# A change to a kernel

A Trainium2 kernel in raw Bass. Each change is traced through the code before it is run; then its result is given, and at the end why.

## The inputs

From the reference program:

~~~python
D_MODEL = 2048
BATCH = 1
SEQ = 256
DEPTH = 1
D_CONV = D_MODEL // 2
CONV_GROUPS = 16
CONV_WIDTH = 3
D_ATTN = D_MODEL - D_CONV
N_HEADS = 8
HEAD_DIM = D_ATTN // N_HEADS
D_MIX = D_CONV + D_ATTN
D_IN = 4 * D_CONV + 4 * D_ATTN
MOBA_BLOCK = 256
MOBA_TOPK = 3
Q_CHUNK = 64
EPS = 1e-6
CONV_WIDTH_2 = D_MODEL // 2
CONV_KERNEL = 31
SSM_WIDTH = D_MODEL // 2
SSM_GROUP = 16
SSM_GROUPS = SSM_WIDTH // SSM_GROUP
SSM_STATE = 64
N_BRANCHES = 2
IN_WIDTH = 2 * CONV_WIDTH_2 + SSM_WIDTH + N_BRANCHES * D_MODEL
PEER_HEADS = 8
PEER_KEYS = 128
PEER_EXPERTS = PEER_KEYS * PEER_KEYS
PEER_QDIM = 256
PEER_HALF = PEER_QDIM // 2
PEER_TOPK = 16
PEER_TOKEN_BLOCK = 128
RMS_EPS = 1e-6
LN_EPS = 1e-5
DT_MIN = 1e-3
DT_MAX = 1e-1
_drawn_inputs = setup_inputs
def setup_inputs(seed=0):
    out = dict(first_inputs(seed))
    for name, value in second_inputs(seed + 1).items():
        if name != "x":
            out[name + "_2"] = value
    return out
def setup_inputs(seed=0):
    import zlib
    import numpy as np
    out = dict(_drawn_inputs(seed))
    spreads = {}
    factors = {'norm_mix_2': 3.772,
     'b_gate_2': 26.162,
     'conv_b_dw_2': 13.373,
     'conv_ln_g_2': 13.105,
     'conv_ln_b_2': 24.348,
     'ssm_a_re_2': 64.0,
     'ssm_a_im_2': 19.653,
     'ssm_log_dt_2': 20.602,
     'ssm_b_re_2': 31.662,
     'ssm_b_im_2': 31.44,
     'ssm_c_re_2': 32.6,
     'ssm_c_im_2': 30.749,
     'norm_final_2': 20.167,
     'norm_ffn_2': 13.841}
    for name, (base, spread) in spreads.items():
        noise = np.random.default_rng([zlib.crc32(name.encode()), seed]).standard_normal(out[name].shape)
        drawn = base * np.exp(spread * noise) if base else spread * noise
        out[name] = __import__('jax').numpy.asarray(drawn.astype(out[name].dtype))
    for name, factor in factors.items():
        out[name] = (out[name] * factor).astype(out[name].dtype)
    return out
~~~

## The kernel

This version passes the check below. Parts that the changes do not touch are left out, as marked.

~~~python
from contextlib import ExitStack, contextmanager
import concourse.bass as bass
import concourse.mybir as mybir
F32 = mybir.dt.float32
F32R = mybir.dt.float32r
I32 = mybir.dt.int32
U32 = mybir.dt.uint32
ALU = mybir.AluOpType
ACT = mybir.ActivationFunctionType
AX_X = mybir.AxisListType.X
P = 128
T = 256
TT = T // P
D = 2048
KD = D // P
HALF = D // 2
KH = HALF // P
# ... lines 18 to 21 left out
GROUPS, STATE, GCH = 64, 64, 16
PAIRS = GROUPS // 2
HPAIRS = PAIRS // 2
CHUNK = 16
CHUNKS = T // CHUNK
TAPS2 = 31
PEER_H, PEER_K, KEYS = 8, 16, 128
# ... lines 29 to 31 left out
PICKS = PEER_H * PEER_K
# ... lines 33 to 43 left out
ROW = [row_of(s) for s in range(4 * PICKS)]
USES = [ROW[:s].count(ROW[s]) for s in range(4 * PICKS)]
# ... lines 46 to 50 left out
PSLOTS = 2
# ... lines 52 to 99 left out
class Chain:
    def __init__(self, eng, sem):
        self.eng, self.sem, self.n, self.base = eng, sem, 0, 0
    def step(self, ins):
        ins.then_inc(self.sem, 1)
        self.n += 1
    def wait(self, but=0):
        self.eng.wait_ge(self.sem, self.base + (self.n - but))
    def do(self, ins):
        self.step(ins)
        self.wait()
    @contextmanager
    def loop(self, start, end, steps):
        before = self.n
# ... lines 114 to 118 left out
def build(nc, d):
    ctx = ExitStack()
    with ctx:
        def sb(name, shape, dt=F32):
            return ctx.enter_context(nc.sbuf_tensor(name, shape, dt))
        def sem(name):
            return ctx.enter_context(nc.semaphore(name))
# ... lines 126 to 135 left out
        scan_ws = sb("scan_ws", [P, 3584])
        ident = sb("ident", [P, P])
        ones = sb("ones", [P, P])
        lam_f = sb("lam_f", [P, 4, PAIRS])
        small = sb("small", [P, 64])
        ps = ctx.enter_context(nc.psum_tensor("ps", [P, 8, 512], F32))
        norm_ws, params = scan_ws[:, 0:2048], scan_ws[:, 3072:3584]
        powers = scan_ws[:, 2048:3072].rearrange("p (c j r) -> p c j r", c=2, j=CHUNK)
        minus_im = scan_ws[:, 512:1024].rearrange("p (j r) -> p j r", j=CHUNK)
        crossed = scan_ws[:, 512:3584].rearrange("p (c x) -> p c x", c=2)[:, :, 0:CHUNK * PAIRS].rearrange("p c (j r) -> p c j r", j=CHUNK)
        slots_f = slots[:, :, :].rearrange("p a b -> p (a b)")
        x_f = x_t[:, :, :].rearrange("p a b -> p (a b)")
        op_a, op_b = opnd[:, 0], opnd[:, 1]
        o_low, o_high = o_parts[:, 0], o_parts[:, 1]
        normed_in = slots[:, 24:40, :]
        ln_rstd = norm_ws[:, 256:512]
        skip_diag = norm_ws[:, 0:512].rearrange("p (a b) -> p a b", a=4)
        def conv_out(t, n=1):
            return slots[:, 56 + t:56 + t + n, :] if t < KH else op_b[:, t:t + n, :]
        def slot(s, n=1):
            if isinstance(s, int):
                return slots_f[:, s * T:(s + n) * T]
            return slots_f[:, bass.ds(s * T, n * T)]
        sdev, rstd = norm_ws[:, 0:512], norm_ws[:, 512:1024]
        sq_acc = norm_ws[:, 256:512]
# ... lines 161 to 167 stand in the diff
        att_s, att_p, att_pt = work[:, 1024:1408], work[:, 1408:1792], work[:, 1792:2176]
        b_nat = work[:, 2176:3200].rearrange("p (c r h) -> p c r h", c=2, r=PAIRS)
        mask = work[:, 3200:3584]
        b_diag = work[:, 4096:6144].rearrange("p (c r h) -> p c r h", c=2, r=PAIRS)
        xs = work[:, :].rearrange("p (j c r k) -> p j c r k", j=CHUNK, c=2, r=HPAIRS)
        h_tok = work[:, 0:4096].rearrange("p (a b) -> p a b", a=TT)
        y_tok = work[:, 4096:8192].rearrange("p (a b) -> p a b", a=TT)
        ssm_raw = slots_f[:, 56 * T:56 * T + 3 * PAIRS].rearrange("p (a b) -> p a b", a=3)
        ssm_tmp = slots_f[:, 58 * T:58 * T + 10 * PAIRS].rearrange("p (a b) -> p a b", a=10)
        x_sq = work[:, 0:4 * T].rearrange("p (a b) -> p a b", a=4)
        bt = slots_f[:, 56 * T:64 * T].rearrange("p (c a b) -> p c a b", c=2, a=KH)
        ct = slots_f[:, 48 * T:56 * T].rearrange("p (c a b) -> p c a b", c=2, a=KH)
        subt = slots_f[:, SUBT0 * T:(SUBT0 + 8) * T].rearrange("p (a b) -> p a b", a=16)
        key_s = x_f.rearrange("p (t a b) -> p t a b", t=TT, a=16)
        diag = x_f[:, 0:2048].rearrange("p (a b) -> p a b", a=16)
        gain_b = x_f[:, 2048:4096]
        tk = slots_f[:, TOPK0 * T:64 * T]
        tk_s, tk_if = tk[:, 0:256], tk[:, 256:512]
        tk_iu = tk[:, 512:768].bitcast(U32)
        tk_cand, tk_best = tk[:, 768:1024], tk[:, 1024:1152]
        tk_pos, tk_hi, tk_lo = (tk[:, 1152 + 128 * n:1280 + 128 * n].bitcast(U32) for n in range(3))
        tk_hif, tk_lof, tk_e1, tk_e2 = (tk[:, 1536 + 128 * n:1664 + 128 * n] for n in range(4))
        picks = tk[:, 2048:2304].bitcast(U32)
        gates, dots, pick_w = tk[:, 2304:2560], tk[:, 2560:2816], tk[:, 2816:3072]
        iota16 = tk[:, 3072:3088]
        zero_row = tk[:, 3088:3600]
        onehot = norm_ws[:, :]
# ... lines 195 to 201 left out
        ps_v = ps[:, 0:4, :]
        ps_bu = [ps[:, bank, :] for bank in (4, 5, 6, 7)]
        x_in = [sem(f"x_in{g}") for g in range(4)]
        raw_landed = [sem(f"raw_landed{b}") for b in range(NSLAB)]
        params_in, ssm_in, b_in, c_in, subk_in, gain_in = (sem(n) for n in ("params_in", "ssm_in", "b_in", "c_in", "subk_in", "gain_in"))
        consts_ready, mask_ready, c_signed = sem("consts_ready"), sem("mask_ready"), sem("c_signed")
        consts_set, mask_set = sem("consts_set"), sem("mask_set")
        eps_ready = sem("eps_ready")
        x_paired, x_squared = sem("x_paired"), sem("x_squared")
        proj_done, proj_freed = sem("proj_done"), sem("proj_freed")
        w_high_ready, w_low_ready = sem("w_high_ready"), sem("w_low_ready")
        o_high_ready, o_low_ready = sem("o_high_ready"), sem("o_low_ready")
        misc_done, misc_freed = sem("misc_done"), sem("misc_freed")
        bu_done, bu_freed, cy_done, skip_ready = sem("bu_done"), sem("bu_freed"), sem("cy_done"), sem("skip_ready")
        squared, sq_summed, acc_summed = sem("squared"), sem("sq_summed"), sem("acc_summed")
        rooted, rstd_ready, h_scaled = sem("rooted"), sem("rstd_ready"), sem("h_scaled")
        dve_step = sem("dve_step")
        bdiag_ready, powers_ready = sem("bdiag_ready"), sem("powers_ready")
        head_squared, head_summed, qk_ready, v_copied, v_turned, v_ready = (
            sem(n) for n in ("head_squared", "head_summed", "qk_ready", "v_copied", "v_turned", "v_ready"))
        scores_done, nmax_ready, exp_ready, probs_ready, probs_turned, pt_ready, out_done, out_ready = (
            sem(n) for n in ("scores_done", "nmax_ready", "exp_ready", "probs_ready", "probs_turned", "pt_ready",
                             "out_done", "out_ready"))
        half_read, zc_silu = sem("half_read"), sem("zc_silu")
        za_silu, yconv_raw, y_final = sem("za_silu"), sem("yconv_raw"), sem("y_final")
        scanned, z_ready, conv_done, centred, ln_scaled, conv_act = (
            sem(n) for n in ("scanned", "z_ready", "conv_done", "centred", "ln_scaled", "conv_act"))
        val_gated, merged = sem("val_gated"), sem("merged")
        picks_ready, best_ready, best_exp, dots_ready, gelu_ready, w_ready, diag_ready = (
            sem(n) for n in ("picks_ready", "best_ready", "best_exp", "dots_ready", "gelu_ready", "w_ready", "diag_ready"))
# ... lines 232 to 239 stand in the diff
        M_TOK, M_S = list(range(M_B + 4, M_B + 12)), []
        def tokens_after(n):
            return (8, 9) if n == 1 else (10, 11) if n == 2 else (12, 13) if n == 3 else (14, 15) if n == 5 else ()
        for n in range(16):
            for u in tokens_after(n):
                M_TOK.append(M_B + 4 + len(M_TOK) + len(M_S))
            if n in SCORE_AFTER:
                M_S.append(M_B + 4 + len(M_TOK) + len(M_S))
        block = ctx.enter_context(nc.Block())
        @block.sync
        def _(sp):
            for g in range(4):
                sp.dma_start(x_t[:, 4 * g:4 * g + 4, :], d["x"][:, 4 * g:4 * g + 4, :]).then_inc(x_in[g], 16)
            w_in, w_out, w_in2, w_val, w_gate, w_cv, w_out2, w_q = (d[n] for n in (
                "w_in", "w_out", "w_in_2", "ssm_w_val_2", "ssm_w_gate_2", "conv_w_out_2", "w_out_2", "peer_w_q_2"))
            def load(w, slab, last_tile):
                at = len(slab_ends)
                if at >= NSLAB:
                    sp.wait_ge(proj_done, slab_ends[at - NSLAB])
                sp.dma_start(w_raw[:, at % NSLAB, :], w[slab]).then_inc(raw_landed[at % NSLAB], 16)
                slab_ends.append(last_tile)
            slab_ends = []
            for t in range(32):
                if t == NSLAB:
                    sp.dma_start(b_nat, d["ssm_b"]).then_inc(b_in, 16)
                load(w_in, 4 * KH + t, TILE_IN + t + 1)
            for part in (0, 2, 1, 3):
                for t in range(KH):
                    load(w_in, part * KH + t, TILE_IN + len(slab_ends) + 1)
            for t in range(16):
                load(w_out, t, TILE_OUT + t + 1)
                if t == 8:
                    sp.wait_ge(y_final, 1 + KH)
                    sp.dma_start(ct, d["ssm_c"]).then_inc(c_in, 16)
            for t, (kind, n) in enumerate(BRANCH):
                load(w_in2, BRANCH_SLAB[kind] + n, TILE_IN2 + t + 1)
            for t in range(32):
                load(w_in2, 3 * KH + t, TILE_GATE + t + 1)
            for j in range(8):
                load(w_cv, j, TILE_CV + 2 * j + 2)
            for u in range(8):
                for m, w in enumerate((w_val, w_gate)):
                    load(w, u, TILE_VG + 4 * u + 2 * m + 2)
            for t in range(4):
                load(w_out2, t, TILE_OUT2 + t + 1)
            sp.wait_ge(merged, KD)
            sp.dma_start(subt, d["peer_sub_keys_2"]).then_inc(subk_in, 16)
            for t in range(4, 16):
                load(w_out2, t, TILE_OUT2 + t + 1)
            for t in range(16):
                load(w_q, t, TILE_WQ + t + 1)
# ... lines 291 to 301 stand in the diff
            nc.gpsimd.memset(ones[:, :], 1.0).then_inc(consts_ready, 1)
            pool.wait_ge(consts_set, 1)
            nc.gpsimd.affine_select(out=ident[:, :], in_=ident[:, :], compare_op=ALU.not_equal, fill=1.0, base=0,
                                    pattern=[[-1, P]], channel_multiplier=1).then_inc(consts_ready, 1)
            nc.gpsimd.memset(mask, 0.0).then_inc(mask_set, 1)
            pool.wait_ge(mask_set, 1)
            for lo in (0, 2 * P):
                nc.gpsimd.affine_select(out=mask[:, lo:lo + P], in_=mask[:, lo:lo + P], compare_op=ALU.is_ge,
                                        fill=-3.0e38, base=0, pattern=[[-1, P]],
                                        channel_multiplier=1).then_inc(mask_ready, 1)
            pool.wait_ge(merged, KD)
            nc.gpsimd.iota(iota16, pattern=[[1, 16]], base=0, channel_multiplier=0,
                           allow_small_or_imprecise_dtypes=True).then_inc(zero_ready, 1)
            nc.gpsimd.memset(zero_row, 0.0).then_inc(zero_ready, 1)
            def gather(s, col, table):
                b = ROW[s]
                if USES[s] > 0:
                    pool.wait_ge(row_free[b], USES[s])
                nc.gpsimd.indirect_dma_start(
                    rows[b], None, table, bass.IndirectOffsetOnAxis(ap=picks[:, col:col + 1], axis=0),
                ).then_inc(gathered[b], 16)
            for t in range(TT):
                for v, table in ((0, d["peer_u_2"][0]), (1, d["peer_v_2"][0])):
                    parts = [(*heads, n + 1) for n, heads in enumerate(HEAD_PARTS)] if t == v == 0 \
                        else [(0, PEER_H, len(HEAD_PARTS) + t)]
                    for first, last, ready in parts:
                        pool.wait_ge(picks_ready, ready)
                        for i in range(first * PEER_K, last * PEER_K):
                            s = (2 * t + v) * PICKS + i
# ... lines 331 to 335 left out
                            gather(s, t * PICKS + i, table)
        @block.tensor
        def _(pe):
            slabs = []
            def tile(tile0, t, operand, order=None, ready=None):
# ... lines 341 to 349 left out
                for k in order:
                    if ready is not None:
                        pe.wait_ge(*ready(k))
                    mm = nc.tensor.matmul(ps_p[:, t % PSLOTS, :], w[:, k, :], operand[:, k, :], start=(k == order[0]),
                                          stop=(k == order[-1]))
                mm.then_inc(proj_done, 1)
            def split_product(i, sub=0, kts=KD, order=None, ready=None, place=lambda k: k):
# ... lines 357 to 373 left out
                for k in order:
                    mm = nc.tensor.matmul(out, low[:, k, :], o_high[:, place(k), :], start=False, stop=(k == order[-1]))
                mm.then_inc(proj_done, 1)
            def wide_product(i, order=None, ready=None, place=lambda k: k):
# ... lines 378 to 390 left out
                for k in order:
                    mm = nc.tensor.matmul(out[:, 1, :], low[:, k, :], o_high[:, place(k), :], start=False, stop=(k == order[-1]))
                mm.then_inc(proj_done, 1)
# ... lines 394 to 399 left out
            def sum_square(n, count, q0, r):
# ... lines 401 to 403 left out
                nc.tensor.matmul(ps_n[:, 0:T], ones[:, :], sq[:, n % SQ, :], start=(n == 0),
                                 stop=(n == count - 1), skip_group_check=True).then_inc(sq_summed, 1)
# ... lines 406 to 414 left out
            for n in [*range(0, 8, 2), *range(8, KD)]:
                if n < 8:
                    pe.wait_ge(x_paired, n // 2 + 1)
                elif n < 12:
# ... lines 419 to 421 left out
                nc.tensor.matmul(ps_n[:, 0:T], ones[:, :], sq[:, n % SQ, :] if n < 12 else x_sq[:, n - 12, :], start=(n == 0),
                                 stop=(n == KD - 1), skip_group_check=True).then_inc(sq_summed, 2 if n < 8 else 1)
# ... lines 424 to 455 left out
            for t in range(8):
                wide_product(split_in(56 + t))
                for n in range(4):
                    if t < 2:
                        sum_square(4 * t + n, KH, 16, 10)
                    elif t in (4, 5):
# ... lines 462 to 479 left out
            def ssm_inputs(a):
# ... lines 481 to 483 left out
                for c in range(2):
                    for j in range(4):
                        if c == 0 and a > 0:
                            pe.wait_ge(bu_freed, 4 * (a - 1) + j + 1)
                        mm = nc.tensor.matmul(ps_bu[j][:, c * T:(c + 1) * T], bt[32 * j:32 * j + 32, c, a, :],
                                              slot(SSM0 + a)[32 * j:32 * j + 32, :], start=True, stop=True)
                mm.then_inc(bu_done, 1)
            def ssm_outputs(half):
                pe.wait_ge(scanned, half + 1)
                pe.wait_ge(c_signed, 1)
                for n in range(4):
                    a = 4 * half + n
                    pe.wait_ge(skip_ready, a + 1)
                    nc.tensor.matmul(ps_bu[n][:, 0:T].rearrange("p (j k) -> p j k", j=CHUNK), skip_diag[:, n, :],
                                     slot(SSM0 + a).rearrange("p (k j) -> p j k", j=CHUNK), start=True, stop=False, skip_group_check=True)
                    for c in range(2):
                        for j in range(4):
                            mm = nc.tensor.matmul(ps_bu[n][32 * j:32 * j + 32, 0:T].rearrange("p (j k) -> p j k", j=CHUNK), ct[:, c, a, 32 * j:32 * j + 32],
                                                  xs[:, :, c, 4 * n + j, :], start=False, stop=(c == 1), skip_group_check=True)
                    mm.then_inc(cy_done, 1)
# ... lines 504 to 512 left out
            for t in range(32):
# ... lines 514 to 517 left out
                elif SSM_IN <= t < SSM_IN + 4:
                    ssm_inputs(t - SSM_IN + 4)
                elif t == LN_MEAN:
# ... lines 521 to 523 left out
                    for n in range(KH):
                        mm = nc.tensor.matmul(ps_n[:, 0:T], ones[:, :], slot(CONV0 + n), start=(n == 0), stop=(n == KH - 1))
                    mm.then_inc(centred, 1)
                elif t == LN_VAR:
# ... lines 528 to 544 left out
            def head_scores(h):
                pe.wait_ge(proj_freed, freed(TILE_WQ + 2 * h + 2))
                if h == 0:
                    pe.wait_ge(subk_in, 16)
                bank = misc_bank(M_S[h], False)
                for t in range(TT):
                    for c in range(2):
                        mm = nc.tensor.matmul(bank[:, (2 * t + c) * P:(2 * t + c + 1) * P],
                                              slot(2 * h + c)[:, t * P:(t + 1) * P], subt[:, 2 * h + c, :], start=True, stop=True)
                mm.then_inc(misc_done, 1)
            def tokens(u):
                bank = misc_bank(M_TOK[u], u == 0)
                src, t, g = (x_t, op_b)[u // 8], (u // 4) % 2, u % 4
                for j in range(4):
                    tr = nc.tensor.transpose(bank[:, j * P:(j + 1) * P], src[:, 4 * g + j, t * P:(t + 1) * P], ident[:, :])
                tr.then_inc(misc_done, 1)
            pe.wait_ge(proj_freed, freed(TILE_WQ))
            for u in range(8):
                tokens(u)
            for n in range(16):
                tile(TILE_WQ, n, op_b, ready=(lambda k: (h_scaled, 2 * KD + k + 1)) if n == 0 else None)
                for u in tokens_after(n):
                    tokens(u)
                if n in SCORE_AFTER:
                    head_scores(SCORE_AFTER.index(n))
            pe.wait_ge(zero_ready, 2)
            pe.wait_ge(misc_freed, M_S[-1] + 1)
            for t in range(TT):
                if t > 0:
# ... lines 574 to 592 stand in the diff
                return nc.scalar.activation(dst, src, ACT.Copy)
            act.dma_start(params, d["params"]).then_inc(params_in, 16)
            act.dma_start(ssm_raw, d["ssm_rates"]).then_inc(ssm_in, 16)
            act.wait_ge(eps_ready, 2)
            def split_high(i):
                s = split_slab(i)
                act.wait_ge(raw_landed[s % NSLAB], 16 * (s // NSLAB + 1))
                if i >= NHIGH:
                    act.wait_ge(proj_done, split_tile(i - NHIGH) + 1)
                act_copy(w_high[:, i % NHIGH, :], w_raw[:, s % NSLAB, :]).then_inc(w_high_ready, 1)
            def square(n, q0, src):
                if q0 + n >= SQ:
                    act.wait_ge(sq_summed, q0 if n < SQ else q0 + n - SQ + 1)
                nc.scalar.activation(sq[:, n % SQ, :], src, ACT.Square).then_inc(squared, 1)
            def root(r, q_end, width, eps=eps_c, summed=sq_summed):
                act.wait_ge(summed, q_end)
                if r > 1:
                    act.wait_ge(rstd_ready, r - 1)
                nc.scalar.activation(sdev[:, 0:T], ps_n[:, 0:T], ACT.Sqrt, bias=eps, scale=1.0 / width).then_inc(rooted, 1)
            def half_out(t):
                act.wait_ge(proj_done, TILE_IN + t + 1)
                act_copy(slot(t), ps_w[:, t % PSLOTS, 0, :]).then_inc(half_read, 1)
            def read_out(tile0, n, dst, func=ACT.Copy, **kw):
                act.wait_ge(proj_done, tile0 + (n + 1))
                return nc.scalar.activation(dst, ps_p[:, n % PSLOTS, :], func, **kw).then_inc(proj_freed, 1)
            nc.scalar.activation(small[:, 52:53], eps_c, ACT.Square)
            for n in range(12):
# ... lines 620 to 623 left out
                nc.scalar.activation(sq[:, n % SQ, :], x_t[:, n, :], ACT.Square).then_inc(squared, 1 if n < 11 else 5)
            nc.scalar.activation(small[:, 52:53], eps_c, ACT.Sqrt)
# ... lines 626 to 636 left out
            def head_inputs(head):
                act.wait_ge(sq_summed, KD)
                nc.scalar.activation(sq[:, 0, :], slot(head + Q0), ACT.Square).then_inc(head_squared, 1)
                nc.scalar.activation(sq[:, 1, :], slot(head + K0), ACT.Square).then_inc(head_squared, 1)
                act_copy(att_v, slot(head + V0)).then_inc(v_copied, 1)
            def one_head(head):
# ... lines 643 to 650 left out
                for j, (lo, hi) in enumerate(((0, P), (P, 3 * P))):
                    act.wait_ge(nmax_ready, head + 1)
                    nc.scalar.activation(att_p[:, lo:hi], att_s[:, lo:hi], ACT.Exp, bias=att_nmax[:, j:j + 1],
                                         scale=HEAD_DIM ** -0.5, accum_out=att_sum[:, j:j + 1]).then_inc(exp_ready, 1)
# ... lines 655 to 673 left out
            for t in range(8):
                if t == 4:
                    act.wait_ge(yconv_raw, 1)
                for n in range(4):
                    if t < 2:
                        square(4 * t + n, 16, slot(Q0 + 4 * t + n))
                    elif t in (4, 5):
# ... lines 681 to 687 left out
                if t == 1:
                    root(10, 24, HALF)
                elif t == 2:
                    nc.scalar.activation(slot(ZA0, KH), slot(ZA0, KH), ACT.Silu).then_inc(za_silu, 1)
                elif t == 5:
                    root(11, 32, HALF)
            conv_gate(6)
            half_out(63)
            for k in range(KD):
# ... lines 697 to 699 left out
                elif k >= KH:
# ... lines 701 to 705 left out
                elif k == KH + 3:
                    split_high(SPLIT_OUT + 1)
            def out_squares(tile0, split0, q0, beside=None):
                for n in range(KD):
                    if n == KD - 1:
                        nc.scalar.activation(small[:, 52:53], eps_c, ACT.Sqrt)
# ... lines 712 to 717 left out
            def ssm_matrices(n):
# ... lines 719 to 723 left out
                elif n == 12:
# ... lines 725 to 748 left out
            for t, (kind, n) in enumerate(BRANCH):
# ... lines 750 to 752 left out
                elif t in (SPLIT_AT, SPLIT_AT + 1):
# ... lines 754 to 756 left out
                elif first + 4 <= t < first + 8:
# ... lines 758 to 762 left out
            for t in range(32):
# ... lines 764 to 769 left out
                elif t == SSM_OUT + 1:
                    for a in range(4):
                        ssm_gelu(a)
                elif t == LN_MEAN:
                    act.wait_ge(centred, 1)
                    nc.scalar.activation(sdev[:, 0:T], ps_n[:, 0:T], ACT.Copy, scale=1.0 / HALF).then_inc(rooted, 1)
                elif t == LN_SQUARE:
                    act.wait_ge(centred, 2)
                    for k in range(KH):
                        nc.scalar.activation(slot(LNSQ0 + k), slot(CONV0 + k), ACT.Square).then_inc(squared, 1)
                elif t == LN_VAR:
                    root(14, 56, HALF, ln_eps_c)
                elif t == LN_OUT:
# ... lines 783 to 786 left out
            for t in range(16):
# ... lines 788 to 790 left out
                elif t < 8:
                    skip_matrix(t)
                elif t in (11, 13):
# ... lines 794 to 813 left out
                merged_high(n)
            out_squares(TILE_OUT2, SPLIT_OUT2, 56)
            root(15, 2, D, summed=acc_summed)
            def scores_out(h):
                m = M_S[h]
                act.wait_ge(misc_done, m + 1)
                act_copy(x_f.rearrange("p (t a) -> p t a", t=TT)[:, :, 2 * h * KEYS:2 * (h + 1) * KEYS],
                         ps_m[:, m % 2, :].rearrange("p (t a) -> p t a", t=TT)).then_inc(misc_freed, 1)
            def tokens_out(u):
                act.wait_ge(misc_done, M_TOK[u] + 1)
                dst, t, g = (y_tok, h_tok)[u // 8], (u // 4) % 2, u % 4
                act_copy(dst[:, t, 512 * g:512 * g + 512], ps_m[:, M_TOK[u] % 2, :]).then_inc(misc_freed, 1)
            for u in range(8):
                tokens_out(u)
            for n in range(16):
                read_out(TILE_WQ, n, slot(n))
                for u in tokens_after(n):
                    tokens_out(u)
                if n in SCORE_AFTER:
                    scores_out(SCORE_AFTER.index(n))
            def softmax_exp(t):
                act.wait_ge(best_ready, t + 1)
                nc.scalar.activation(gates[:, t * P:(t + 1) * P], gates[:, t * P:(t + 1) * P], ACT.Exp).then_inc(best_exp, 1)
            softmax_exp(0)
            for t in range(TT):
# ... lines 839 to 854 stand in the diff
        @block.vector
        def _(dve):
            own = Chain(dve, dve_step)
            v = nc.vector
            v.memset(eps_c, EPS).then_inc(eps_ready, 1)
            v.memset(ln_eps_c, LN_EPS).then_inc(eps_ready, 1)
            v.memset(ps_p, 0.0).then_inc(proj_freed, PSLOTS)
            v.memset(ps_o, 0.0).then_inc(out_ready, 1)
            for m in range(4):
                dve.wait_ge(squared, 2 * m + 2)
                a = 2 * m % SQ
                v.tensor_tensor(sq[:, a, :], sq[:, a, :], sq[:, a + 1, :], ALU.add).then_inc(x_paired, 1)
            dve.wait_ge(x_in[3], 16)
            for n in range(4):
                v.tensor_tensor(x_sq[:, n, :], x_t[:, 12 + n, :], x_t[:, 12 + n, :], ALU.mult).then_inc(x_squared, 1)
            dve.wait_ge(params_in, 16)
            def sum_out(t):
                if t < PLAIN:
                    dve.wait_ge(proj_done, TILE_IN + t + 1)
                    v.tensor_copy(slot(t), ps_p[:, t % PSLOTS, :]).then_inc(proj_freed, 1)
                else:
                    dve.wait_ge(half_read, t - PLAIN + 1)
                    v.tensor_tensor(slot(t), slot(t), ps_w[:, t % PSLOTS, 1, :], ALU.add).then_inc(proj_freed, 1)
            def input_tile(t):
                sum_out(t - 2)
# ... lines 880 to 901 left out
            def scal(out, in0, s1, s2, op0, op1):
                own.do(v.tensor_scalar(out, in0, s1, s2, op0, op1))
            def stt(out, in0, s, in1, op0, op1):
                own.do(v.scalar_tensor_tensor(out=out, in0=in0, scalar=s, in1=in1, op0=op0, op1=op1))
            def tt(out, a, b, op):
                own.do(v.tensor_tensor(out, a, b, op))
# ... lines 908 to 917 left out
            def exp_scale(n, r, p, s):
# ... lines 919 to 921 left out
                for half in (r, n):
                    scal(s.bitcast(I32), half, 127.0, 8388608.0, ALU.add, ALU.mult)
# ... lines 924 to 978 left out
            own.do(v.reciprocal(t1, t0))
# ... lines 980 to 995 left out
            while n < CHUNK:
# ... lines 997 to 999 left out
                for c, (p, q, op) in enumerate(((by_re, by_im, ALU.subtract), (by_im, by_re, ALU.add))):
                    own.step(v.tensor_tensor(s0, re, p, ALU.mult))
                    own.do(v.tensor_tensor(s1, im, q, ALU.mult))
                    own.do(v.tensor_tensor(powers[:, c, n:2 * n, :], s0, s1, op))
# ... lines 1004 to 1008 left out
            own.do(v.memset(b_diag, 0.0))
# ... lines 1010 to 1012 left out
            for c, (p, q, op) in enumerate(((f_re, f_im, ALU.subtract), (f_im, f_re, ALU.add))):
                input_tile(LAM_AFTER + 4 + c)
                own.step(v.tensor_tensor(pw3, b_nat[:, 0, :, :], p, ALU.mult))
                own.do(v.tensor_tensor(pw4, b_nat[:, 1, :, :], q, ALU.mult))
                for s in range(2):
                    half = slice(s * STATE, (s + 1) * STATE)
                    own.step(v.tensor_tensor(b_diag[half, c, :, s * GCH:(s + 1) * GCH], pw3[half], pw4[half], op))
                own.wait()
            v.tensor_copy(small[:, 40:41], small[:, 0:1]).then_inc(bdiag_ready, 1)
            for i in range(LAM_AFTER + 6, 25):
                input_tile(i)
            def conv_tap(tap):
                lag = 2 - tap
                for n in range(KH):
# ... lines 1027 to 1030 left out
                    else:
                        ins = v.scalar_tensor_tensor(out=y[:, lag:T], in0=u[:, 0:T - lag], scalar=w, in1=y[:, lag:T],
# ... lines 1033 to 1036 left out
            for head in range(HEADS):
# ... lines 1038 to 1049 left out
                own.do(v.tensor_tensor(att_s, ps_s, mask, ALU.add))
                own.step(v.tensor_reduce(att_max[:, 0:1], att_s[:, 0:P], AX_X, ALU.max))
                own.do(v.tensor_reduce(att_max[:, 1:2], att_s[:, P:3 * P], AX_X, ALU.max))
# ... lines 1053 to 1055 left out
                own.do(v.reciprocal(att_rsum, att_sum))
# ... lines 1057 to 1060 left out
                if head == HEADS - 2:
                    dve.wait_ge(proj_freed, freed(BG0))
                    own.do(v.tensor_tensor(slot(CG0, KH), slot(CG0, KH), slot(HC0, KH), ALU.mult))
                    conv_tap(2)
                elif head == HEADS - 1:
# ... lines 1066 to 1105 left out
            def add_residual(tile0, split0, q0):
                for n in range(KD + 2):
                    if n < KD:
                        dve.wait_ge(proj_done, tile0 + n + 1)
                        own.do(v.tensor_tensor(x_t[:, n, :], x_t[:, n, :], ps_w[:, n % PSLOTS, 0, :], ALU.add))
# ... lines 1111 to 1114 left out
                    elif n > 3:
# ... lines 1116 to 1127 left out
            own.do(v.tensor_scalar(minus_im, powers[:, 1], -1.0, None, ALU.mult))
            prod = [norm_ws[:, 1024 + 512 * n:1536 + 512 * n] for n in range(2)]
            def scan(half):
                dve.wait_ge(bu_freed, 16 * (half + 1))
                pairs = slice(HPAIRS * half, HPAIRS * half + HPAIRS)
                def rotate(here, source, j, width):
                    by_re, by_im = (prod[n][:, 0:2 * HPAIRS * width].rearrange("p (c r k) -> p c r k", c=2, r=HPAIRS) for n in range(2))
                    part = lambda c: source[:, c].unsqueeze(1).broadcast_to([P, 2, HPAIRS, width])
                    power = lambda table: table[:, :, j, pairs].unsqueeze(3).broadcast_to([P, 2, HPAIRS, width])
                    own.wait()
                    own.step(v.tensor_tensor(by_re, part(0), power(powers), ALU.mult))
                    own.step(v.tensor_tensor(by_im, part(1), power(crossed), ALU.mult))
# ... lines 1140 to 1143 left out
                for j in range(1, CHUNK):
                    rotate(xs[:, j], xs[:, j - 1], 0, CHUNKS)
                    if half == 1:
                        beside_scan(j)
                last = xs[:, CHUNK - 1]
                for k in range(1, CHUNKS):
                    rotate(last[:, :, :, k:k + 1], last[:, :, :, k - 1:k], CHUNK - 1, 1)
                for j in range(CHUNK - 1):
                    rotate(xs[:, j, :, :, 1:CHUNKS], last[:, :, :, 0:CHUNKS - 1], j, CHUNKS - 1)
                    if half == 1 and j == 7:
# ... lines 1154 to 1156 left out
                v.tensor_copy(small[:, 41 + half:42 + half], small[:, 0:1]).then_inc(scanned, 1)
# ... lines 1158 to 1174 left out
            def centre():
                dve.wait_ge(rooted, 13)
                acc = slots[:, CONV0:CONV0 + KH, :]
                own.do(v.tensor_tensor(acc, acc, sdev[:, 0:T].unsqueeze(1).broadcast_to([P, KH, T]), ALU.subtract))
                v.tensor_copy(small[:, 46:47], small[:, 0:1]).then_inc(centred, 1)
                v.tensor_copy(small[:, 47:48], small[:, 0:1]).then_inc(rstd_ready, 1)
# ... lines 1181 to 1191 left out
            def beside_scan(j):
                if j in LOW_STEPS:
                    split_low(SPLIT_GATE + 19 + LOW_STEPS.index(j))
                elif j == 5:
                    centre()
                elif j == 10:
                    scale_conv()
            def gate_values(u):
                dve.wait_ge(proj_freed, freed(TILE_VG + 4 * u + 4))
                own.do(v.tensor_tensor(slot(val(u), 2), slot(val(u), 2), slot(val(u) + 2, 2), ALU.mult))
# ... lines 1202 to 1218 left out
            v.tensor_copy(small[:, 43:44], small[:, 0:1]).then_inc(conv_done, 1)
# ... lines 1220 to 1240 left out
            def best16(src, val, idx):
                n = range(len(src))
                for half in range(2):
                    at = slice(8 * half, 8 * half + 8)
# ... lines 1245 to 1249 left out
                    if half == 0:
# ... lines 1251 to 1253 left out
            def head_picks(t, h):
# ... lines 1255 to 1259 left out
                own.do(v.tensor_tensor(tk_cand.rearrange("p (a b) -> p a b", a=16),
# ... lines 1261 to 1263 left out
            def experts(t, first, last):
                own.wait()
                dve.wait_ge(zero_ready, 1)
                n, at = (last - first) * PEER_K, slice(first * PEER_K, last * PEER_K)
                keys = slice(first * 2 * PEER_K, last * 2 * PEER_K)
                own.step(v.tensor_scalar(tk_hi[:, at], tk_pos[:, at], 4, None, ALU.logical_shift_right))
                own.step(v.tensor_scalar(tk_lo[:, at], tk_pos[:, at], 15, None, ALU.bitwise_and))
                own.do(v.tensor_copy(tk_if[:, keys], tk_iu[:, keys]))
                own.step(v.tensor_copy(tk_hif[:, at], tk_hi[:, at]))
                own.do(v.tensor_copy(tk_lof[:, at], tk_lo[:, at]))
                i4 = tk_if[:, keys].rearrange("p (h c k) -> p h c k", h=last - first, c=2)
                hot = onehot[:, 0:n * 16].rearrange("p (n a) -> p n a", a=16)
                hot4 = onehot[:, 0:n * 16].rearrange("p (h k a) -> p h k a", h=last - first, k=PEER_K)
                for c, (pos, e) in enumerate(((tk_hif, tk_e1), (tk_lof, tk_e2))):
                    own.do(v.tensor_tensor(hot, pos[:, at].unsqueeze(2).broadcast_to([P, n, 16]),
                                           iota16.unsqueeze(1).broadcast_to([P, n, 16]), ALU.is_equal))
                    own.do(v.tensor_tensor(hot4, hot4, i4[:, :, c, :].unsqueeze(2).broadcast_to([P, last - first, PEER_K, 16]), ALU.mult))
                    own.do(v.tensor_reduce(e[:, at], hot, AX_X, ALU.add))
                ids = picks[:, t * P + first * PEER_K:t * P + last * PEER_K]
                ins = v.scalar_tensor_tensor(out=ids, in0=tk_e1[:, at], scalar=float(KEYS), in1=tk_e2[:, at], op0=ALU.mult, op1=ALU.add)
                ins.then_inc(picks_ready, 1)
            def softmax(t):
                g, best = (a.rearrange("p (h k) -> p h k", h=PEER_H) for a in (gates[:, t * P:(t + 1) * P], tk_best))
                own.wait()
                v.tensor_tensor(g, best, best[:, :, 0:1].broadcast_to([P, PEER_H, PEER_K]), ALU.subtract).then_inc(best_ready, 1)
                dve.wait_ge(best_exp, t + 1)
                own.do(v.tensor_reduce(head_sum, g, AX_X, ALU.add))
                own.do(v.reciprocal(head_rs, head_sum))
                own.do(v.tensor_tensor(g, g, head_rs.unsqueeze(2).broadcast_to([P, PEER_H, PEER_K]), ALU.mult))
            def dot_row(t, i):
                s = 2 * t * PICKS + i
                b, at = ROW[s], t * P + i
                dve.wait_ge(gathered[b], 16 * (USES[s] + 1))
                v.scalar_tensor_tensor(out=rows[b], in0=rows[b], scalar=1.0, in1=h_tok[:, t, :], op0=ALU.mult,
                                       op1=ALU.mult, accum_out=dots[:, at:at + 1]).then_inc(row_free[b], 1)
            def weigh(t):
                for b in range(ROWS):
                    dve.wait_ge(row_free[b], uses_before(b, (2 * t + 1) * PICKS))
                v.tensor_copy(small[:, 48:49], small[:, 0:1]).then_inc(dots_ready, PICKS)
                dve.wait_ge(gelu_ready, t + 1)
                cols = slice(t * P, (t + 1) * P)
                v.tensor_tensor(pick_w[:, cols], pick_w[:, cols], gates[:, cols], ALU.mult).then_inc(w_ready, 1)
                dve.wait_ge(w_ready, t + 1)
            def add_row(t, i):
                s = (2 * t + 1) * PICKS + i
                b, at = ROW[s], t * P + i
                dve.wait_ge(gathered[b], 16 * (USES[s] + 1))
                v.scalar_tensor_tensor(out=y_tok[:, t, :], in0=rows[b], scalar=pick_w[:, at:at + 1], in1=y_tok[:, t, :],
# ... lines 1312 to 1329 stand in the diff
            for h in range(PEER_H):
                head_picks(0, h)
                for first, last in HEAD_PARTS:
                    if h == last - 1:
                        experts(0, first, last)
                if h < len(DOTS_AFTER):
                    if h == 0:
                        dve.wait_ge(misc_freed, M_TOK[11] + 1)
                    for i in range(done, done + DOTS_AFTER[h]):
                        dot_row(0, i)
                    done += DOTS_AFTER[h]
            softmax(0)
            for i in range(done, PICKS):
                dot_row(0, i)
            weigh(0)
            for i in range(1, PICKS, 2):
                add_row(0, i)
                if i % 8 == 7 and i // 8 < PEER_H:
                    head_picks(1, i // 8)
# ... lines 1349 to 1366 stand in the diff
_IN_SLABS = ("w_in", "w_out", "w_in_2", "conv_w_out_2", "ssm_w_val_2", "ssm_w_gate_2", "w_out_2", "peer_w_q_2")
def in_slabs(w):
    kts = w.shape[0] // P
    n = SLAB // kts
    return w.reshape(kts, P, w.shape[1] // n, n).transpose(2, 1, 0, 3).reshape(-1, P, SLAB)
def by_partition(a):
    return a.reshape(-1, P).T
def turned(inputs, np):
    params = np.zeros((P, 512), np.float32)
    columns = {C_NORM: "norm_gain", C_MIX: "norm_mix_2", C_FFN: "norm_ffn_2", C_COUT: "conv_out_gain", C_AOUT: "attn_out_gain",
               C_CONV: "conv_w", C_QG: "q_norm_gain", C_KG: "k_norm_gain", C_GATE: "b_gate_2", C_CB: "conv_b_dw_2",
               C_LNG: "conv_ln_g_2", C_LNB: "conv_ln_b_2", C_SKIP: "ssm_d_2", C_TAP: "conv_w_dw_2"}
    for c, name in columns.items():
        a = by_partition(inputs[name][0])
        params[:, c:c + a.shape[1]] = a
    def states(a):
        return a.reshape(PAIRS, 2 * STATE).T
    log_dt = np.broadcast_to(inputs["ssm_log_dt_2"][0][:, None], (GROUPS, STATE))
    rates = np.stack([states(a) for a in (inputs["ssm_a_re_2"][0], inputs["ssm_a_im_2"][0], log_dt)], axis=1)
    b = np.stack([inputs[n][0].reshape(PAIRS, P, GCH).transpose(1, 0, 2) for n in ("ssm_b_re_2", "ssm_b_im_2")], axis=1)
    c = np.zeros((P, 2, KH, P), np.float32)
    for n, name in enumerate(("ssm_c_re_2", "ssm_c_im_2")):
        part = inputs[name][0].reshape(KH, KH, GCH, STATE)
        for g in range(KH):
            c[STATE * (g % 2):STATE * (g % 2) + STATE, n, :, GCH * g:GCH * g + GCH] = part[:, g].transpose(2, 0, 1)
# ... lines 1392 to 1409 left out
~~~

## The check

Each version is built for the chip and then run in the instruction-level simulator with its race detector on. The run must end, and the outputs must be finite and agree with the reference within bounds. A version can fail by a data race, a semaphore race, a deadlock, NaN or inf, wrong values, a read of memory that it has not written, or a refusal by the build. The simulator fills memory that was never written with NaN and refuses most reads of bytes that still belong to an earlier tile.

## Change 1, to the kernel above

~~~diff
--- before.py
+++ after.py
@@ -161,7 +161,7 @@
         sq = norm_ws[:, 1024:2048].rearrange("p (a b) -> p a b", a=SQ)
         eps_c, ln_eps_c = small[:, 0:1], small[:, 1:2]
         att_nmax, att_max, att_sum, att_rsum = small[:, 2:4], small[:, 4:6], small[:, 6:8], small[:, 8:10]
-        out_ss, out_sd, out_rs = small[:, 10:12], small[:, 12:14], small[:, 14:16]
+        out_parts, out_ss, out_sd, out_rs = small[:, 54:58], small[:, 10:12], small[:, 12:14], small[:, 14:16]
         head_max, head_sum, head_rs = small[:, 16:24], small[:, 24:32], small[:, 32:40]
         att_qk, att_v = work[:, 0:512], work[:, 512:768]
         att_vtok = work[:, 768:1024].rearrange("p (a b) -> p a b", a=2)
@@ -232,8 +232,8 @@
         zero_ready = sem("zero_ready")
         gathered = [sem(f"gathered{n}") for n in range(ROWS)]
         row_free = [sem(f"row_free{n}") for n in range(ROWS)]
-        v_summed, v_read, y_ready, out_squared, out_rooted, normed, stored = (
-            sem(n) for n in ("v_summed", "v_read", "y_ready", "out_squared", "out_rooted", "normed", "stored"))
+        v_summed, v_read, y_ready, out_squared, out_added, out_rooted, normed, stored = (
+            sem(n) for n in ("v_summed", "v_read", "y_ready", "out_squared", "out_added", "out_rooted", "normed", "stored"))
         def freed(n):
             return n + PSLOTS
         M_B = 0
@@ -291,11 +291,11 @@
             sp.wait_ge(picks_ready, len(HEAD_PARTS) + 1)
             sp.dma_start(gain_b, d["norm_final_2"].partition_broadcast(P)).then_inc(gain_in, 16)
             for t in range(TT):
-                for half in range(2):
-                    cols = slice(half * HALF, (half + 1) * HALF)
-                    sp.wait_ge(normed, 2 * t + half + 1)
+                for part in range(4):
+                    cols = slice(part * 512, (part + 1) * 512)
+                    sp.wait_ge(normed, 4 * t + part + 1)
                     sp.dma_start(d["out"][0, t * P:(t + 1) * P, cols], y_tok[:, t, cols]).then_inc(stored, 16)
-            sp.wait_ge(stored, 16 * 2 * TT)
+            sp.wait_ge(stored, 16 * 4 * TT)
         @block.gpsimd
         def _(pool):
             nc.gpsimd.memset(ident[:, :], 0.0).then_inc(consts_set, 1)
@@ -574,19 +574,19 @@
                     pe.wait_ge(v_read, t)
                 for c in range(4):
                     nc.tensor.matmul(ps_v[:, c, :], zero_row[:, 0:P], zero_row, start=True, stop=False, skip_group_check=True)
-                for i in range(0, PICKS, 2):
+                for i in range(t, PICKS, 2):
                     s = (2 * t + 1) * PICKS + i
                     b = ROW[s]
                     pe.wait_ge(diag_ready, (t * PICKS + i) // 2 + 1)
                     pe.wait_ge(gathered[b], 16 * (USES[s] + 1))
+                    last = i >= PICKS - 2
                     for c in range(4):
                         mm = nc.tensor.matmul(ps_v[:, c, :], diag[:, i // 2 % 16, :], rows[b][:, c * 512:(c + 1) * 512],
-                                              start=False, stop=False, skip_group_check=True)
-                    mm.then_inc(row_free[b], 1)
-                for c in range(4):
-                    mm = nc.tensor.matmul(ps_v[:, c, 0:8], zero_row[:, 0:P], zero_row[:, 0:8], start=False, stop=True,
-                                          skip_group_check=True)
-                mm.then_inc(v_summed, 1)
+                                              start=False, stop=last, skip_group_check=True)
+                        if last:
+                            mm.then_inc(v_summed, 1)
+                    if not last:
+                        mm.then_inc(row_free[b], 1)
         @block.scalar
         def _(act):
             def act_copy(dst, src):
@@ -839,16 +839,18 @@
                 act.wait_ge(dots_ready, (t + 1) * PICKS)
                 nc.scalar.activation(pick_w[:, t * P:(t + 1) * P], dots[:, t * P:(t + 1) * P], ACT.Gelu_apprx_tanh).then_inc(gelu_ready, 1)
                 act.wait_ge(w_ready, t + 1)
-                for i in range(0, PICKS, 2):
+                for i in range(t, PICKS, 2):
                     if i >= 32:
                         before = (2 * t + 1) * PICKS + i - 32
                         act.wait_ge(row_free[ROW[before]], USES[before] + 1)
                     nc.scalar.activation(diag[:, i // 2 % 16, :], ident[:, :], ACT.Copy,
                                          scale=pick_w[:, t * P + i:t * P + i + 1]).then_inc(diag_ready, 1)
                 nc.scalar.activation(small[:, 52:53], eps_c, ACT.Sqrt)
-                act.wait_ge(y_ready, t + 1)
-                nc.scalar.activation(onehot, y_tok[:, t, :], ACT.Square, accum_out=out_ss[:, t:t + 1]).then_inc(out_squared, 1)
-                act.wait_ge(out_squared, t + 1)
+                for c in range(4):
+                    act.wait_ge(y_ready, 4 * t + c + 1)
+                    nc.scalar.activation(onehot[:, c * 512:(c + 1) * 512], y_tok[:, t, c * 512:(c + 1) * 512], ACT.Square,
+                                         accum_out=out_parts[:, c:c + 1]).then_inc(out_squared, 1)
+                act.wait_ge(out_added, t + 1)
                 nc.scalar.activation(out_sd[:, t:t + 1], out_ss[:, t:t + 1], ACT.Sqrt, bias=eps_c, scale=1.0 / D).then_inc(out_rooted, 1)
                 if t == 0:
                     softmax_exp(1)
@@ -1312,18 +1314,24 @@
                                        op0=ALU.mult, op1=ALU.add).then_inc(row_free[b], 1)
                 dve.wait_ge(row_free[b], USES[s] + 1)
             def add_sums(t):
-                dve.wait_ge(v_summed, t + 1)
-                own.do(v.tensor_tensor(y_tok[:, t, :].rearrange("p (c n) -> p c n", c=4), y_tok[:, t, :].rearrange("p (c n) -> p c n", c=4),
-                                       ps_v, ALU.add))
-                v.tensor_copy(small[:, 49:50], small[:, 0:1]).then_inc(v_read, 1)
-            def sums_ready():
-                v.tensor_copy(small[:, 50:51], small[:, 0:1]).then_inc(y_ready, 1)
+                for c in range(4):
+                    cols = slice(c * 512, (c + 1) * 512)
+                    dve.wait_ge(v_summed, 4 * t + c + 1)
+                    v.tensor_tensor(y_tok[:, t, cols], y_tok[:, t, cols], ps_v[:, c, :], ALU.add).then_inc(y_ready, 1)
+                dve.wait_ge(y_ready, 4 * t + 4)
+                if t == 0:
+                    v.tensor_copy(small[:, 49:50], small[:, 0:1]).then_inc(v_read, 1)
+            def add_squares(t):
+                dve.wait_ge(out_squared, 4 * t + 4)
+                v.tensor_reduce(out_ss[:, t:t + 1], out_parts, AX_X, ALU.add).then_inc(out_added, 1)
             def finish(t):
+                if t == 1:
+                    add_squares(t)
                 dve.wait_ge(out_rooted, t + 1)
                 own.do(v.reciprocal(out_rs[:, t:t + 1], out_sd[:, t:t + 1]))
                 dve.wait_ge(gain_in, 16)
-                for half in range(2):
-                    cols = slice(half * HALF, (half + 1) * HALF)
+                for part in range(4):
+                    cols = slice(part * 512, (part + 1) * 512)
                     v.scalar_tensor_tensor(out=y_tok[:, t, cols], in0=y_tok[:, t, cols], scalar=out_rs[:, t:t + 1],
                                            in1=gain_b[:, cols], op0=ALU.mult, op1=ALU.mult).then_inc(normed, 1)
             done = 0
@@ -1349,18 +1357,18 @@
                 elif i == 8 * PEER_H + 7:
                     experts(1, 0, PEER_H)
             add_sums(0)
-            sums_ready()
             for i in range(PICKS):
-                if i == 8:
+                if i == 4:
+                    add_squares(0)
+                elif i == 8:
                     finish(0)
                 elif i == 12:
                     softmax(1)
                 dot_row(1, i)
             weigh(1)
-            for i in range(1, PICKS, 2):
+            for i in range(0, PICKS, 2):
                 add_row(1, i)
             add_sums(1)
-            sums_ready()
             finish(1)
 _DIRECT = ["w_in", "w_out", "w_in_2", "conv_w_out_2", "ssm_w_val_2", "ssm_w_gate_2", "w_out_2", "peer_w_q_2", "peer_u_2", "peer_v_2",
            "norm_final_2"]
~~~

### Trace

1. The diff, hunk by hunk.
   - Views: adds `out_parts` = `small[:, 54:58]`.
   - Semaphores: adds `out_added`.
   - SP: the store of `y_tok` goes from two halves to four parts. It waits on `normed` at 4t+part+1, and the last wait is `stored` 128.
   - PE: token block t takes picks `range(t, PICKS, 2)`. The closing matmuls over 8 columns are gone. The last pick carries `stop=last` and increments `v_summed` once per bank. `row_free[b]` is incremented only when `not last`.
   - ACT: the same pick range for `diag`. The square is cut into four, waits on `y_ready` at 4t+c+1 and writes `out_parts`. The root waits on `out_added`.
   - DVE: `add_sums` works per bank. `v_read` is incremented only for t = 0. `add_squares` is new, and `finish` works in four parts.
   - DVE main order: `add_squares(0)` at i = 4, and `add_row(1, i)` takes even i.

2. Store counts. `normed` rises four times per t, to 4 and then 8. SP waits 1..4 and 5..8, and eight stores of 16 make 128 = 16*4*2. These agree.

3. Do the picks split without overlap? For t = 0, PE takes 0, 2, ..., 126 and DVE takes 1, 3, ..., 127. For t = 1, PE takes 1, 3, ..., 127 and DVE takes 0, 2, ..., 126. Every pick is covered once.

4. Do the `diag` counts follow? PE waits `(t * PICKS + i) // 2 + 1`.
   - t = 0: i = 0 gives 1, i = 64 gives 33, i = 126 gives 64.
   - t = 1: i = 1 gives 129//2+1 = 65, i = 65 gives 97, i = 127 gives 128.

   ACT issues 64 copies per t, so the counts match. Slots `i // 2 % 16` run 0, 1, ..., 15, 0. At t = 1, i = 33 ACT overwrites slot 0 and waits on the row release of pick 1, which PE used with slot 0. The highest `before` is pick 94 or 95, which is never the last pick. What about the first 16 copies of t = 1 over slots last read in t = 0? They follow ACT's `out_added` wait, which follows the squares, `y_ready` and then `v_summed` of the last matmuls. PE matmuls complete in program order, so this closes.

5. PSUM. The four zero matmuls start the banks with `start=True` over 512 columns, and the picks add. Does removing the 8-column closers lose anything? The Trainium skill's PSUM page says `last_mm` has no observable effect on hardware, and the last pick now carries `stop=True` on each whole bank. DVE reads bank c after `v_summed` 4t+c+1, while PE may still be writing banks c+1 to 3. Those are different banks, so there is no collision. For t = 1 PE waits `v_read` 1, issued after DVE waited `y_ready` 4, so the first zero matmul does not overtake a read of `ps_v`.

6. Squares. ACT reads quarter c after `y_ready` 4t+c+1 and writes `out_parts[:, c]`. DVE waits `out_squared` 4t+4 before the reduce over four columns, and ACT waits `out_added` t+1 before the root. The squares of t = 1 rewrite `out_parts` only after `out_added` 1, when the reduce has completed. All four columns are written before they are read. Printed uses of `small` go up to column 53; other uses in left-out lines cannot be checked. `finish(0)` at i = 8 needs `out_rooted` 1, which needs `add_squares(0)` at i = 4, earlier on the same queue: no cycle. `finish(1)` calls `add_squares(1)` itself first.

7. Row releases. The old PE code had `mm.then_inc(row_free[b], 1)` for every PE pick. The new code is:
   `last = i >= PICKS - 2`
   `if not last: mm.then_inc(row_free[b], 1)`.
   For t = 0, i = 126 ≥ 126, so `last` is true at s = 128 + 126 = 254. For t = 1 it is true at i = 127, s = 511. Two releases are gone. Is either one counted by a later wait?

8. For s = 511, no gather or dot follows. `USES` of any other s does not include it, since it is the last of 512. ACT's `before` never reaches it, and `v_summed` covers its completion. That omission is harmless.

9. For s = 254, 257 uses still follow. Let b = ROW[254] and u = USES[254]. Before it, `row_free[b]` has u. Its own release would make u + 1. Does another engine supply it? The printed releases are `dot_row` (v = 0 uses), `add_row` (its own picks) and PE's other picks. `add_sums(0)` waits on `v_summed` and increments only `y_ready` and `v_read`. Nothing printed adds to `row_free[b]` for s = 254, so the count stays at u.

10. Who waits for it? The next gather s' with ROW[s'] = b has USES[s'] = u + 1, and Pool executes
    `pool.wait_ge(row_free[b], USES[s])`, that is row_free[b] ≥ u + 1. Every later release of b belongs to a use whose gather sits behind this wait on Pool's queue. `row_of` and `ROWS` are in left-out lines, so the exact s' cannot be named. A row is 2048 fp32 = 8 KiB per partition, so at most about 26 rows fit in 208 KiB, and 257 later uses pass over them.

11. Could the row map spare b from any later use? Even then `weigh(1)` waits, for every b,
    `dve.wait_ge(row_free[b], uses_before(b, (2*t+1)*PICKS))` with bound 3*128 = 384. By its name and by its role at t = 0, this counts the uses of b with s < 384, and s = 254 is among them. The releases available by then number one fewer. Further releases come from s ≥ 384: PE's t = 1 picks need `diag_ready` 65, which needs `w_ready` 2, which DVE issues inside `weigh(1)` after this wait. `add_row(1, ...)` also stands after it. The circle is closed whatever the row map.

12. Does anything fail before the stop? The first token block runs through with the orderings of steps 4 to 6. When Pool blocks, `gathered` stops rising for later rows, DVE stops in a `dot_row` of t = 1 (or in `weigh(1)`), PE stops at its diag wait, and SP waits for `normed` 5.

13. Weighing. Picks, diag slots, banks and square counts hold. The dropped release at s = 254 is certain on every schedule and leaves waits that no later increment can meet. The forecast is a hang during the second token block, with no earlier race visible in the printed lines.

Verdict before the run: it deadlocks (chance of passing: 4 in 100).

### Result

The version deadlocked.

~~~text
DeadlockException: Deadlock detected!
simulate(): machine quiescent with 24 timeline(s) still parked — deadlock:
  core 0 I-10524: parked on SemWait { wait: SyncWait { sync_type: semaphore, id: 176, ant_name: Some("diag_ready"), wait_mode: sem_ge_imm, wait_value: Some(65), wait_reg: None }, receive_overhead_ns: 12 }
  core 0 I-12455: parked on SemWait { wait: SyncWait { sync_type: semaphore, id: 171, ant_name: Some("best_ready"), wait_mode: sem_ge_imm, wait_value: Some(2), wait_reg: None }, receive_overhead_ns: 8 }
  core 0 I-1561: parked on SemWait { wait: SyncWait { sync_type: semaphore, id: 191, ant_name: Some("row_free2"), wait_mode: sem_ge_imm, wait_value: Some(25), wait_reg: None }, receive_overhead_ns: 8 }
[cut]
~~~

## Trying a fix

Step 9 found this fault and step 10 its waiter. `row_free2` at 25 fits `pool.wait_ge(row_free[b], USES[s])` after the lost release of s = 254; `diag_ready` 65 and `best_ready` 2 are waits downstream. The message is cut. DVE, knowing all four sums complete, can release.

~~~diff
--- before.py
+++ after.py
@@ -1322,4 +1322,5 @@
                 if t == 0:
                     v.tensor_copy(small[:, 49:50], small[:, 0:1]).then_inc(v_read, 1)
+                    v.tensor_copy(small[:, 50:51], small[:, 0:1]).then_inc(row_free[ROW[2 * PICKS - 2]], 1)
             def add_squares(t):
                 dve.wait_ge(out_squared, 4 * t + 4)
~~~

`add_sums(0)` has waited for `v_summed` 4, so the matmuls of s = 254 have read the row before it is released, once. The next gather of that row and `weigh(1)` then get their counts. Column 50 lost its old writer with `sums_ready`. Risks: s = 255 sharing the row would stop DVE earlier, and left-out lines may use columns 54 to 57 or hide another wait. Both look unlikely. Chance of passing: 88 in 100.

The patched version passed the check.

The run confirms that s = 254 was the only missing release that stopped the kernel, in the simulator; the patched version was not run on a chip. The patch cures the fault and keeps every hunk, but that row is now freed only after DVE's four bank sums, so PE's release at the last matmul is given up. DVE could release it right after its wait for `v_summed` 4. That s = 255 uses another row was a guess at the left-out row map, which the pass bears out.

## Why change 1 failed

The rule comes from the code: a wait needs as many increments as it names, so a completion that gives up one semaphore for another still owes the first to every later wait that counts it. Before the change, PE released the row after each of its picks, and separate closing matmuls carried `v_summed`, so no pick had to choose between the two. A chip would hang as well, since its semaphore count would stop in the same place; not run.

The trace in hindsight. The forecast was right, by the true cause. Steps 7, 9 and 10 decided it. One small slip: step 6, "Printed uses of `small` go up to column 53"; the highest is `small[:, 52:53]`, column 52.

Step 10 left the row unnamed because `row_of` is not printed; the message points to row 2, likely with `USES[254]` = 24. Step 11 inferred `uses_before` from its name and was not needed. Step 12 left two stopping places; `best_ready` 2 settles a stop before `softmax(1)`, so not in `weigh(1)`. Its "SP waits for `normed` 5" stays open, as the printed part of the message does not show whether `finish(0)` ran. The patched version adds only the release of s = 254, and its pass bears out step 8 in the simulator: s = 511 needs none.

To carry over. When a change moves a completion increment from one semaphore to another on the last trip of a loop, check for each outer trip whether anything later still waits for the dropped one: the last pick of the first token block is not the last use of its row.
